# A change to a kernel

A Trainium2 kernel in Tile. Each change is traced through the code before it is run; then its result is given, and at the end why.

## The inputs

From the reference program:

~~~python
D_MODEL = 1024
BATCH = 1
SEQ = 256
DEPTH = 1
D_MIX = D_MODEL
ATT_WIDTH = D_MIX // 2
RET_WIDTH = D_MIX - ATT_WIDTH
ATT_HEADS = 8
ATT_KV_HEADS = 2
ATT_HEAD_DIM = ATT_WIDTH // ATT_HEADS
IDX_HEADS = 4
IDX_DIM = 64
TOPK_MAX = 256
Q_BLOCK = 128
RET_HEADS = 4
RET_HEAD_DIM = RET_WIDTH // RET_HEADS
RET_CHUNK = 128
ROPE_BASE = 10000.0
N_BUCKETS = 32
MAX_DISTANCE = 128
N_EXPERTS = 32
TOP_K = 4
D_FF = D_MODEL
SWIGLU_ALPHA = 1.702
SWIGLU_LIMIT = 7.0
MOE_BLOCK = 256
LN_EPS = 1e-5
DN_ALPHA = (2 * DEPTH) ** 0.25
DN_BETA = (8 * DEPTH) ** -0.25
IN_SPLITS = (ATT_WIDTH, ATT_KV_HEADS * ATT_HEAD_DIM, ATT_KV_HEADS * ATT_HEAD_DIM,
             IDX_HEADS * IDX_DIM, IDX_DIM, IDX_HEADS,
             RET_WIDTH, RET_WIDTH, RET_WIDTH, RET_WIDTH)
D_IN = sum(IN_SPLITS)
kernel_name = "dsa_retention_hybrid_moe_deepnorm"
_drawn_inputs = setup_inputs
def setup_inputs(seed: int = 0) -> dict:
    key = jax.random.key(seed)
    ks = jax.random.split(key, 20)
    f32 = jnp.float32
    D = D_MODEL
    nrm = lambda k, s: jax.random.normal(k, s, f32)
    col_scale = np.ones((D_IN,), np.float32)
    offs = np.concatenate([[0], np.cumsum(IN_SPLITS)])
    for j in (2, 8):
        col_scale[offs[j]:offs[j + 1]] = DN_BETA
    w_in = nrm(ks[3], (DEPTH, D, D_IN)) * D ** -0.5 * jnp.asarray(col_scale)
    return {
        "x": nrm(ks[0], (BATCH, SEQ, D)),
        "c": nrm(ks[1], (BATCH, D)),
        "rel_bias": nrm(ks[2], (N_BUCKETS, ATT_HEADS)) * 0.5,
        "w_ada": nrm(ks[4], (DEPTH, D, 6 * D)) * D ** -0.5 * 0.2,
        "b_ada": nrm(ks[5], (DEPTH, 6 * D)) * 0.01,
        "w_in": w_in,
        "ret_norm_g": 1.0 + 0.05 * nrm(ks[6], (DEPTH, RET_WIDTH)),
        "w_out": nrm(ks[7], (DEPTH, D_MIX, D)) * D_MIX ** -0.5 * DN_BETA,
        "ln1_g": 1.0 + 0.05 * nrm(ks[8], (DEPTH, D)),
        "ln1_b": 0.01 * nrm(ks[9], (DEPTH, D)),
        "w_router": nrm(ks[10], (DEPTH, D, N_EXPERTS)) * D ** -0.5,
        "b_router": 0.01 * nrm(ks[11], (DEPTH, N_EXPERTS)),
        "w_gate_up": nrm(ks[12], (DEPTH, N_EXPERTS, D, 2 * D_FF)) * D ** -0.5 * DN_BETA,
        "b_gate_up": 0.01 * nrm(ks[13], (DEPTH, N_EXPERTS, 2 * D_FF)),
        "w_down": nrm(ks[14], (DEPTH, N_EXPERTS, D_FF, D)) * D_FF ** -0.5 * DN_BETA,
        "b_down": 0.01 * nrm(ks[15], (DEPTH, N_EXPERTS, D)),
        "ln2_g": 1.0 + 0.05 * nrm(ks[16], (DEPTH, D)),
        "ln2_b": 0.01 * nrm(ks[17], (DEPTH, D)),
    }
def setup_inputs(seed=0):
    import zlib
    import numpy as np
    out = dict(_drawn_inputs(seed))
    spreads = {}
    factors = {'b_ada': 4.021,
     'ret_norm_g': 4.169,
     'ln1_b': 4.172,
     'b_router': 7.644,
     'b_gate_up': 25.749,
     'b_down': 8.0,
     'ln2_b': 5.761,
     'rel_bias': 2.757}
    for name, (base, spread) in spreads.items():
        noise = np.random.default_rng([zlib.crc32(name.encode()), seed]).standard_normal(out[name].shape)
        drawn = base * np.exp(spread * noise) if base else spread * noise
        out[name] = __import__('jax').numpy.asarray(drawn.astype(out[name].dtype))
    for name, factor in factors.items():
        out[name] = (out[name] * factor).astype(out[name].dtype)
    return out
~~~

## The kernel

This version passes the check below. Parts that the changes do not touch are left out, as marked.

~~~python
import math
from contextlib import ExitStack
import numpy as np
import concourse.bass as bass
import concourse.tile as tile
from concourse import mybir
F32 = mybir.dt.float32
F32R = mybir.dt.float32r
I32 = mybir.dt.int32
AF = mybir.ActivationFunctionType
OP = mybir.AluOpType
AX = mybir.AxisListType
SEQ, D, H = 256, 1024, 8
E, FF, CAP = 32, 1024, 64
NEG, PICKED, PAD = -1.0e30, -3.0e38, 3.0e38
ALPHA = 2.0 ** 0.25
EPS = 1e-5
RING = 6
MODS = 2
SPLIT = 192
ROUNDS = 19
def constants():
    f = np.float32
    i = np.arange(128)
    ident = np.eye(128, dtype=f)
    flip = ident[::-1].copy()
    below = (i[:, None] < i[None, :]).astype(f)
    acausal = np.where(i[None, :] > i[:, None], f(NEG), f(0))
    inv = (f(1.0) / (f(10000.0) ** (np.arange(0, 128, 2, dtype=f) / f(128)))).astype(f)
    ang = (np.arange(SEQ, dtype=f)[:, None] * inv[None, :]).astype(f).T
    cos = np.concatenate([np.cos(ang), np.cos(ang)]).astype(f)
    sin = np.concatenate([np.sin(ang), -np.sin(ang)]).astype(f)
    cst = np.concatenate([ident, flip, below, acausal, cos, sin], 1)
    u = 255 - np.arange(384)
    n = np.maximum(u, 0)
    nf = np.maximum(n, 1).astype(f)
    large = 16 + (np.log(nf / f(16)) / f(math.log(8.0)) * f(16)).astype(np.int32)
    bucket = np.where(n < 16, n, np.minimum(large, 31))
    hot = np.zeros((33, 384), f)
    hot[bucket, np.arange(384)] = 1
    hot[:, u < 0] = 0
    hot[32, u < 0] = 1
    lg = np.log(1.0 - 2.0 ** (-5.0 - np.arange(4)))
    dec = np.zeros((1, 4 * 384))
    for h in range(4):
        dec[0, h * 384:h * 384 + 256] = np.exp(lg[h] * np.arange(256)) * 128 ** -0.5
        dec[0, h * 384 + 256:(h + 1) * 384] = np.exp(-lg[h] * i)
    return {"cst": cst.astype(f), "hot": hot, "dec": dec.astype(f)}
def layer(ctx, tc, t, out):
    nc = tc.nc
    V, A, G, T = nc.vector, nc.scalar, nc.gpsimd, nc.tensor
    keep = ctx.enter_context(tc.tile_pool(name="keep", bufs=1))
    ring = ctx.enter_context(tc.tile_pool(name="ring", bufs=RING))
    psum = ctx.enter_context(tc.tile_pool(name="psum", bufs=2, space=bass.MemoryType.PSUM))
    dram = ctx.enter_context(tc.tile_pool(name="dram", bufs=1, space=bass.MemoryType.DRAM))
    pre = ExitStack()
    wk = pre.enter_context(tc.tile_pool(name="wk", bufs=1))
    def ps(tag, shape=(128, 512), name=None):
        return psum.tile(list(shape), F32, name=name or "ps_" + tag, tag=tag, bufs=4 if tag == "g" else 2)
    def mm(o, l, r, start=True, stop=True):
        T.matmul(o, l, r, start=start, stop=stop)
    def sb(name, *shape, pool=None, dt=F32, bufs=1, tag=None):
        return (pool or wk).tile(list(shape), dt, name=name, tag=tag or name, bufs=bufs)
    load = nc.sync.dma_start
    small = A.dma_start
    def spare(name, i, dt=F32):
        return ring.tile([128, 2048], dt, name=name, tag=f"x{i}", bufs=1)
    def rtile():
        return ring.tile([128, 2048], F32, name="w", tag="w", bufs=RING)
# ... lines 70 to 72 left out
    ident = sb("ident", 128, 128, pool=keep)
    small(out=ident, in_=t["cst"][:, 0:128])
    c8 = sb("c8", 8, 128)
    small(out=c8, in_=t["c"].rearrange("o (k p) -> (o k) p", p=128))
    rel = sb("rel", 33, H)
    V.memset(rel[32:33], NEG)
    small(out=rel[0:32], in_=t["rel_bias"])
    hot = scr7[0:33, 0, 0:384]
    small(out=hot, in_=t["hot"])
    ones = sb("ones", 128, 128, pool=keep)
    G.memset(ones, 1.0)
    slots = sb("slots", 128, CAP, pool=keep)
    G.iota(slots, pattern=[[1, CAP]], base=1, channel_multiplier=0, allow_small_or_imprecise_dtypes=True)
    epsc = sb("epsc", 128, 1, pool=keep)
    G.memset(epsc, EPS)
    sg = sb("sg", 8, 128)
# ... lines 89 to 94 left out
    def mod_bias(part):
        b_ada[part] = sb("b_ada", 128, 512)
        G.memset(b_ada[part], 0.0)
        small(out=b_ada[part][0:128:32], in_=t["b_ada"][0, part * 2048:(part + 1) * 2048].rearrange("(a b) -> a b", b=512))
    def mod_step(part, k):
        if k == 0:
            mods[part] = ps("s", name="pm")
        pm = mods[part]
        w = rtile()
        load(out=w, in_=t["w_ada"][0, k * 128:(k + 1) * 128, part * 2048:(part + 1) * 2048])
        for j in range(4):
            mm(pm[32 * j:32 * j + 32], cT[:, k], w[:, j * 512:(j + 1) * 512], k == 0, k == 7)
    def mod_row(part):
        row = sb("modrow", 128, 512, pool=keep)
        V.tensor_add(row, mods[part], b_ada[part])
        return row
    def mod_cols(row, lo, n):
        pt = ps("t", (128, 4, 128), name="pmt")
        for b in range(4):
            T.transpose(pt[:, b], row[:, b * 128:(b + 1) * 128], ident)
        col = sb(f"mc{lo}{n}", 128, n, 4, bufs=2)
        V.tensor_copy(col, pt.rearrange("p b (j q) -> p j b q", q=32)[:, lo:lo + n, :, 0])
        return col
    def bcast_row(dst, row, j, add):
        pb = ps("t", name="pb")
        mm(pb, ident[:, 32 * j:32 * j + 1].to_broadcast([128, 128]), row)
        V.tensor_scalar(dst, pb, add, None, op0=OP.add)
    mod_bias(0)
    pf = ps("t")
    mm(pf[0:8, 0:384], rel, hot)
    f8 = scr7[0:8, 1, 0:384]
    V.tensor_copy(f8, pf[0:8, 0:384])
    fd = dram.tile([8, 384], F32, name="fd")
    nc.gpsimd.dma_start(out=fd, in_=f8)
    hank = sb("hank", 128, H, 256, tag="k8a")
    fap = fd[:]
    nc.gpsimd.dma_start(out=hank, in_=bass.AP(tensor=fap.tensor, offset=fap.offset, ap=[[1, 128], [384, H], [1, 256]]))
    dec = scr9[0:1, 0:1536]
    small(out=dec, in_=t["dec"])
    decay = scr8[:, 0:1024].rearrange("p (h c) -> p h c", h=4)
    for h in range(4):
# ... lines 136 to 141 left out
    small(out=ret_g, in_=t["ret_norm_g"])
# ... lines 143 to 147 left out
    small(out=ln8[0:8], in_=t["ln1_g"].rearrange("o (k p) -> (o k) p", p=128))
    small(out=ln8[8:16], in_=t["ln1_b"].rearrange("o (k p) -> (o k) p", p=128))
# ... lines 150 to 154 left out
    small(out=cst, in_=t["cst"][:, 128:1024])
# ... lines 156 to 158 left out
    for k in range(8):
        mod_step(0, k)
        if k in (3, 4):
            xs = sb(f"x{k - 3}", 128, D)
            load(out=xs, in_=t["x"][0, (k - 3) * 128:(k - 2) * 128, :])
            xn.append(xs)
    xT = []
    for b in range(8):
        if b % 2 == 0:
            xT.append(ps("g", (128, 2, 256), name="xT"))
        for s in range(2):
            T.transpose(xT[b // 2][:, b % 2, s * 128:(s + 1) * 128], xn[s][:, b * 128:(b + 1) * 128], ident)
    bias = sb("bias", 128, H, 256, pool=keep, tag="nn")
# ... lines 172 to 175 left out
    row = mod_row(0)
# ... lines 177 to 183 left out
        src = xT[b // 2][:, b % 2]
# ... lines 185 to 187 left out
        A.activation(f, src, AF.Identity, bias=sha[:, b:b + 1], scale=sc1[:, b:b + 1])
# ... lines 189 to 191 left out
    def mod_next(n=1):
        for p, k in queue[:n]:
            mod_step(p, k)
        del queue[:n]
# ... lines 196 to 201 left out
        for src, dst in views:
# ... lines 203 to 205 left out
    def w_in(c0, n):
        w = rtile()
        wv = w[:, 0:8 * n].rearrange("p (k c) -> p k c", k=8)
        load(out=wv, in_=t["w_in"][0, :, c0:c0 + n].rearrange("(k p) c -> p k c", p=128))
        hi, lo = split(w, [(w[:, 0:8 * n], lambda d: d[:, 0:8 * n])])
        return [d[:, 0:8 * n].rearrange("p (k c) -> p k c", k=8) for d in (hi, lo)]
    def w_in_q(r):
# ... lines 213 to 220 left out
        return [d.rearrange("p (b k c) -> p b k c", b=2, k=8) for d in (hi, lo)]
    def proj_t(po, w, c0, m):
        hi, lo = w
        for k in range(8):
            mm(po, hi[:, k, c0:c0 + m], hh[:, k], k == 0, False)
            mm(po, hi[:, k, c0:c0 + m], hl[:, k], False, False)
        for k in range(8):
            mm(po, lo[:, k, c0:c0 + m], hh[:, k], False, k == 7)
    def proj_n(po, w, s):
        hi, lo = w
        ss = slice(s * 128, (s + 1) * 128)
# ... lines 232 to 280 left out
        V.tensor_scalar(sc, sc, PICKED, NEG, op0=OP.not_equal, op1=OP.mult)
# ... lines 282 to 303 left out
        for b2 in range(2):
# ... lines 305 to 371 left out
        po = ps("g", (128, 2, 256), name="po")
# ... lines 373 to 378 left out
    at = scr9[:, 0:1536].rearrange("p (h c) -> p h c", h=4)
# ... lines 380 to 388 left out
    cl = sb("cl", 128, 8, 256, dt=F32R, tag="k8c")
    def cat(k, src):
        A.activation(ch[:, k:k + 2], src, AF.Copy)
        V.tensor_sub(cl[:, k:k + 2], src, ch[:, k:k + 2].bitcast(F32))
# ... lines 393 to 395 left out
    for s in range(2):
        po = ps("g", (128, 4, 128), name="po")
# ... lines 398 to 406 left out
        sd = sb("sd", 128, 4, bufs=2)
        A.activation(sd, mv[:, :, 1], AF.Sqrt, bias=epsc)
        V.reciprocal(sd, sd)
        for h in range(4):
            V.tensor_scalar(rn[:, s, h * 128:(h + 1) * 128], po[:, h], mv[:, h, 0:1], sd[:, h:h + 1],
                            op0=OP.subtract, op1=OP.mult)
        V.tensor_mul(rn[:, s], rn[:, s], gr[:, s])
    nn = sb("nn", 128, 2, D, pool=keep, tag="nn")
    mod_bias(1)
    rowb = mod_row(1)
    mod_bias(2)
# ... lines 418 to 423 left out
    small(out=w_rt, in_=t["w_router"][0].rearrange("(k p) e -> p k e", p=128))
    b_rt = sb("b_rt", 1, E)
    small(out=b_rt, in_=t["b_router"])
    wo = []
    for r in range(0, 4, 2):
        w = rtile()
        wv = w.rearrange("p (b c) -> p b c", b=2)
        for g in range(2):
            load(out=wv[64 * g:64 * g + 64],
                 in_=t["w_out"][0, 256 * g + 64 * r:256 * g + 64 * (r + 2), :].rearrange("(b p) c -> p b c", p=64))
        wo.append(w)
    for h in range(0, 4, 2):
        w = rtile()
        load(out=w.rearrange("p (b c) -> p b c", b=2), in_=t["w_out"][0, 512 + 128 * h:512 + 128 * (h + 2), :]
             .rearrange("(b p) c -> p b c", p=128))
        wo.append(w)
    b_gu = sb("b_gu", 128, 512, pool=keep)
    small(out=b_gu, in_=t["b_gate_up"][0].rearrange("e (a b) -> (e a) b", b=512))
    rows_ = sb("rows_", 128, 512, pool=keep)
    b_dn = rows_[0:64]
    small(out=b_dn, in_=t["b_down"][0].rearrange("e (a b) -> (e a) b", b=512))
    for i, n in enumerate(("ln1_g", "ln1_b", "ln2_g", "ln2_b")):
        small(out=rows_[64 + 2 * i:66 + 2 * i], in_=t[n].rearrange("o (a b) -> (o a) b", b=512))
    rowc = mod_row(2)
    cc = mod_cols(rowc, 0, 2)
    ha = sb("ha", 128, 8, pool=keep)
    hb = sb("hb", 128, 8, pool=keep)
    tmp8 = sb("tmp8", 128, 8)
    V.tensor_scalar(tmp8, cc.rearrange("p a b -> p (a b)"), 1.0, None, op0=OP.add)
# ... lines 453 to 457 left out
    def out_proj(ks, s, j):
        ss, js = slice(s * 128, (s + 1) * 128), slice(j * 512, (j + 1) * 512)
        for k in ks:
            hi, lo = [d.rearrange("p (b c) -> p b c", b=2)[:, k % 2, js] for d in wos[k // 2]]
            mm(pz[s][j], ch[:, k, ss], hi, k == 0, False)
            mm(pz[s][j], cl[:, k, ss], hi, False, False)
            mm(pz[s][j], ch[:, k, ss], lo, False, k == 7)
    def out_all(k2):
        for s in range(2):
            for j in range(2):
                out_proj((2 * k2, 2 * k2 + 1), s, j)
    def split_wo(k2):
        wos.append(split(wo[k2], [(wo[k2], lambda d: d)]))
# ... lines 471 to 497 left out
    G.memset(lgt[:, :, 0:4], PAD)
    top = sb("top", 128, 2, 8, pool=keep)
    rest = sb("rest", 128, 2, 36, pool=keep)
    msk = sb("msk", 128, 2, E, pool=keep)
    for s in range(2):
        st = sb("lst", 128, 2, 6, bufs=2)
        pr = ps("s")
        z = nn[:, s]
        for j in range(2):
            js = slice(j * 512, (j + 1) * 512)
            out_proj((6, 7), s, j)
            V.tensor_mul(z[:, js], pz[s][j], ga[:, js])
            V.scalar_tensor_tensor(z[:, js], xn[s][:, js], ALPHA, z[:, js], op0=OP.mult, op1=OP.add)
            pn = ps("t", (128, 4, 128), name="pn")
            for b in range(4):
                T.transpose(pn[:, b], z[:, j * 512 + b * 128:j * 512 + (b + 1) * 128], ident)
# ... lines 514 to 521 left out
        sd = sb("lsd", 128, 2, bufs=2)
# ... lines 523 to 525 left out
        lraw = sb("lraw", 128, E, bufs=2)
        V.scalar_tensor_tensor(lraw, sums[:, 0], sd[:, 1:2], pr[:, 0:E], op0=OP.mult, op1=OP.add)
        V.scalar_tensor_tensor(lgt[:, s, 4:36], lraw, sd[:, 0:1], sums[:, 1], op0=OP.mult, op1=OP.add)
        V.max(top[:, s], lgt[:, s])
        V.match_replace(rest[:, s], top[:, s], lgt[:, s], PICKED)
        V.tensor_scalar(msk[:, s], rest[:, s, 4:36], PICKED, None, op0=OP.is_equal)
        V.tensor_mul(sd[:, 1:2], sd[:, 0:1], sd[:, 1:2])
        A.activation(z, z, AF.Identity, bias=sd[:, 1:2], scale=sd[:, 0:1])
    prk = ps("s", (128, 2, 256), name="prk")
    mm(prk[:, 0, 0:E], below, msk[:, 0])
    mm(prk[:, 1, 0:E], ones, msk[:, 0], True, False)
    mm(prk[:, 1, 0:E], below, msk[:, 1], False, True)
    rk = sb("rk", 128, 2, E, pool=keep)
    V.scalar_tensor_tensor(rk, prk[:, :, 0:E], 1.0, msk, op0=OP.add, op1=OP.mult)
    gate = sb("gate", 128, 2, E, pool=keep)
    def finish_routing():
        nv0 = sb("nv0", 128, 2, pool=keep)
        den = sb("den", 128, 2, pool=keep)
        V.tensor_scalar(nv0, top[:, :, 4], -1.0, None, op0=OP.mult)
        for s in range(2):
            A.activation(gate[:, s], lgt[:, s, 4:36], AF.Exp, bias=nv0[:, s:s + 1], scale=1.0)
            V.scalar_tensor_tensor(gate[:, s], gate[:, s], 1.0, msk[:, s], op0=OP.mult, op1=OP.mult,
                                   accum_out=den[:, s:s + 1])
        V.reciprocal(den, den)
        for s in range(2):
            V.tensor_scalar(gate[:, s], gate[:, s], den[:, s:s + 1], None, op0=OP.mult)
        V.scalar_tensor_tensor(late, rk, float(CAP) + 0.5, gate, op0=OP.is_gt, op1=OP.mult)
        nc.gpsimd.dma_start(out=late_d.rearrange("(s p) e -> p s e", p=128), in_=late)
        most = sb("most", 128, 1, pool=keep)
        V.tensor_reduce(most, rk, axis=AX.XY, op=OP.max)
        pm = ps("s")
        T.transpose(pm[0:1, 0:128], most, ident)
        V.tensor_reduce(most[0:1], pm[0:1, 0:128], axis=AX.X, op=OP.max)
        V.tensor_scalar(over, most[0:1], float(CAP) + 0.5, None, op0=OP.is_gt)
    late = sb("late", 128, 2, E, pool=keep)
    late_d = dram.tile([256, E], F32, name="late_d")
    over = sb("over", 1, 1, pool=keep, dt=I32)
    gf = sb("gf", 128, D, pool=keep)
    pre.close()
    mk = ctx.enter_context(tc.tile_pool(name="mk", bufs=2))
    acc = mk.tile([128, 2, D], F32, name="acc", bufs=1)
    def half_row(r, i, j, scale):
        pb = ps("s", name="pb")
        mm(pb, ident[64:72, 64 + 2 * i + j:65 + 2 * i + j].to_broadcast([8, 128]), rows_[64:72])
        A.activation(r[:, j * 512:(j + 1) * 512], pb, AF.Copy, scale=scale)
    def residual():
        g = mk.tile([128, D], F32, name="ln1g", tag="y")
        b = mk.tile([128, D], F32, name="ln1b", tag="ylast", bufs=1)
        for j in range(2):
            half_row(g, 0, j, ALPHA)
            half_row(b, 1, j, ALPHA)
        for s in range(2):
            G.tensor_mul(acc[:, s], nn[:, s], g)
            G.tensor_add(acc[:, s], acc[:, s], b)
    nslot = [0]
    def slot():
        i = nslot[0]
        nslot[0] += 1
        order = ("w", "w", 0, 1, 8, 7, "w", "w", 9, 6, 10, "w", "w", 2, 3, 4, 5)
        if i < ROUNDS * len(order):
            x = order[i % len(order)]
        else:
            x = [x for x in order if x != 10][(i - ROUNDS * len(order)) % (len(order) - 1)]
        return rtile() if x == "w" else spare("w", x)
    def load_up(e):
        ws = []
        for k in range(8):
            w = slot()
            load(out=w, in_=t["w_gate_up"][0, e, k * 128:(k + 1) * 128, :])
            ws.append(w)
        return ws
    def load_down(e):
        ws = []
        for i in range(4):
            w = slot().rearrange("p (j c) -> p j c", j=2)
            load(out=w, in_=down_rows(e, i))
            ws.append(w)
        return ws
    def load_down_last(e):
        ws = [slot().rearrange("p (j c) -> p j c", j=2) for _ in range(4)]
        for c in range(2):
            cs = slice(c * 512, (c + 1) * 512)
            for i in range(4):
                for js in ((slice(0, 1), slice(1, 2)) if c == 1 and i == 3 else (slice(0, 2),)):
                    load(out=ws[i][:, js, cs], in_=down_rows(e, i)[:, js, cs])
        return ws
    def down_rows(e, i):
        return t["w_down"][0, e, i * 256:(i + 1) * 256, :].rearrange("(p j) c -> p j c", j=2)
    def dispatch(pair):
        e = 2 * pair
        oh = mk.tile([128, 2, 2, CAP], F32, name="oh")
        for s in range(2):
            V.tensor_tensor(oh[:, s], slots[:, None, :].to_broadcast([128, 2, CAP]),
                            rk[:, s, e:e + 2, None].to_broadcast([128, 2, CAP]), op=OP.is_equal)
        xe = mk.tile([128, 8, 128], F32, name="xe")
        for b4 in range(0, 8, 4):
            pg = ps("t", (128, 4, 128), name="pg")
            for b in range(4):
                i = b4 + b
                for s in range(2):
                    mm(pg[:, b], nn[:, s, i * 128:(i + 1) * 128], oh[:, s].rearrange("p e c -> p (e c)"),
                       s == 0, s == 1)
            for b in range(4):
                i = b4 + b
                if b % 2 == 0:
                    V.tensor_scalar(xe[:, i], pg[:, b], ha[:, i:i + 1], hb[:, i:i + 1], op0=OP.mult, op1=OP.add)
                else:
                    A.activation(xe[:, i], pg[:, b], AF.Identity, bias=hb[:, i:i + 1], scale=ha[:, i:i + 1])
        return xe, oh
    def weigh(pair, oh):
        e = 2 * pair
        for s in range(2):
            V.tensor_tensor(oh[:, s], oh[:, s], gate[:, s, e:e + 2, None].to_broadcast([128, 2, CAP]), op=OP.mult)
        po = ps("t", name="pohT")
        for s in range(2):
            T.transpose(po[:, s * 128:(s + 1) * 128], oh[:, s].rearrange("p e c -> p (e c)"), ident)
        ohT = mk.tile([128, 256], F32, name="ohT")
        A.activation(ohT, po[:, 0:256], AF.Copy)
        return ohT
    def swiglu(act, pg, pu):
        g = mk.tile([128, 512], F32, name="sw_g")
        s = mk.tile([128, 512], F32, name="sw_s", bufs=1)
        u = mk.tile([128, 512], F32, name="sw_u")
        V.tensor_scalar(g, pg, 7.0, None, op0=OP.min)
        A.activation(s, g, AF.Sigmoid, scale=1.702)
        V.tensor_scalar(u, pu, 7.0, -7.0, op0=OP.min, op1=OP.max)
        V.tensor_mul(g, g, s)
        act = u if act is None else act
        V.scalar_tensor_tensor(act, u, 1.0, g, op0=OP.add, op1=OP.mult)
        return act
    def up(e, xe, ws):
        pg, pu = ps("g", name="pgate"), ps("g", name="pup")
        x0 = (e % 2) * CAP
        for q, p_ in ((0, pg), (2, pu)):
            for c in range(2):
                r = 4 * e + q + c
                mm(p_[64 * c:64 * c + 64], ident[:, r:r + 1].to_broadcast([128, CAP]), b_gu, True, False)
        for k in range(8):
            w = ws[k]
            for q, p_ in ((0, pg), (2, pu)):
                for c in range(2):
                    mm(p_[64 * c:64 * c + 64], xe[:, k, x0:x0 + CAP], w[:, (q + c) * 512:(q + c + 1) * 512],
                       False, k == 7)
        act = mk.tile([128, 512], F32, name="act")
        swiglu(act, pg, pu)
        return act
    def act_t(act, aT):
        pa = ps("t", (128, 4, 128), name="pact")
        for i in range(2):
            for j in range(2):
                T.transpose(pa[:, 2 * i + j], act[:, 256 * i + j:256 * i + j + 255:2], ident)
        A.activation(aT, pa, AF.Copy)
        return aT
    def down_bias(py, e):
        for c in range(2):
            r = 2 * e + c
            mm(py[64 * c:64 * c + 64], ident[0:64, r:r + 1].to_broadcast([64, CAP]), b_dn, True, False)
    def down_part(py, aT, w, i):
        for j in range(2):
            a = aT[:, 2 * (i % 2) + j, 64 * (i // 2):64 * (i // 2) + 64]
            for c in range(2):
                mm(py[64 * c:64 * c + 64], a, w[:, j, c * 512:(c + 1) * 512], False, i == 3 and j == 1)
    def down_out(py, e, y):
        o = (e % 2) * CAP
        for c in range(2):
            V.tensor_mul(y[o:o + CAP, c], py[64 * c:64 * c + 64], gf[64 * c:64 * c + 64, c * 512:(c + 1) * 512])
    def down(e, act, y, ws):
        aT = act_t(act, mk.tile([128, 4, 128], F32, name="aT"))
        py = ps("s", name="py")
        down_bias(py, e)
        for i in range(4):
            down_part(py, aT, ws[i], i)
        down_out(py, e, y)
    def scatter(y, ohT):
        for s in range(2):
            for c in range(2):
                p_ = ps("s", name="psc")
                mm(p_, ohT[:, s * 128:(s + 1) * 128], y[:, c])
                o = acc[:, s, c * 512:(c + 1) * 512]
                V.tensor_add(o, o, p_)
    def overflow():
        with tc.For_i(0, E) as e:
            bgd = rows_[96:102]
            nc.sync.dma_start(out=bgd[0:4], in_=t["b_gate_up"][0, bass.ds(e, 1), :].rearrange("e (a b) -> (e a) b", b=512))
            nc.sync.dma_start(out=bgd[4:6], in_=t["b_down"][0, bass.ds(e, 1), :].rearrange("e (a b) -> (e a) b", b=512))
            gc = mk.tile([128, 2], F32, name="ov_gc", bufs=1)
            nc.sync.dma_start(out=gc, in_=late_d.rearrange("(s p) e -> p s e", p=128)[:, :, bass.ds(e, 1)]
                              .rearrange("p s e -> p (s e)"))
            for s in range(2):
                h2T = mk.tile([128, 8, 128], F32, name="h2T", tag="y")
                wt = mk.tile([128, 2, 512], F32, name="ov_w", tag="y")
                for b4 in range(0, 8, 4):
                    pn = ps("t", (128, 4, 128), name="pn")
                    for b in range(4):
                        i = b4 + b
                        T.transpose(pn[:, b], nn[:, s, i * 128:(i + 1) * 128], ident)
                        V.tensor_scalar(h2T[:, i], pn[:, b], ha[:, i:i + 1], hb[:, i:i + 1], op0=OP.mult, op1=OP.add)
                p4 = [ps("g", name="ov_p") for _ in range(4)]
                for k in range(8):
                    for q in range(4):
                        w = wt[:, q % 2]
                        nc.sync.dma_start(out=w, in_=t["w_gate_up"][0, bass.ds(e, 1), k * 128:(k + 1) * 128,
                                                                    q * 512:(q + 1) * 512].rearrange("e p c -> p (e c)"))
                        mm(p4[q], h2T[:, k], w, k == 0, False)
                for q in range(4):
                    mm(p4[q], ident[96:102, 96 + q:97 + q].to_broadcast([6, 128]), bgd, False, True)
                acts = [swiglu(None, p4[c], p4[2 + c]) for c in range(2)]
                for c in range(2):
                    act_t(acts[c], acts[c].rearrange("p (i c) -> p i c", i=4))
                py = [ps("s", name="py") for _ in range(2)]
                for i in range(4):
                    for j in range(2):
                        a = acts[i // 2][:, 128 * (2 * (i % 2) + j):128 * (2 * (i % 2) + j) + 128]
                        for c in range(2):
                            w = wt[:, c]
                            nc.sync.dma_start(out=w, in_=t["w_down"][0, bass.ds(e, 1), i * 256:(i + 1) * 256,
                                                                     c * 512:(c + 1) * 512]
                                              .rearrange("e (p j) c -> p (e j) c", j=2)[:, j])
                            mm(py[c], a, w, i == 0 and j == 0, False)
                for c in range(2):
                    mm(py[c], ident[96:102, 100 + c:101 + c].to_broadcast([6, 128]), bgd, False, True)
                    tm = mk.tile([128, 512], F32, name="sw_g")
                    V.tensor_mul(tm, py[c], gf[:, c * 512:(c + 1) * 512])
                    o = acc[:, s, c * 512:(c + 1) * 512]
                    V.scalar_tensor_tensor(o, tm, gc[:, s:s + 1], o, op0=OP.mult, op1=OP.add)
    xe, oh = dispatch(0)
    for j in range(2):
        bcast_row(gf[:, j * 512:(j + 1) * 512], rowc, 2 + j, 1.0)
    finish_routing()
    ohT = weigh(0, oh)
    acts, ys = {}, {}
    for e in range(E - 1):
        if e == E - 4:
            ln2 = spare("ln2", 10).rearrange("p (i c) -> p i c", i=2)
            g2, b2 = ln2[:, 0], ln2[:, 1]
            for i in range(4):
                half_row(ln2[:, i // 2], 2 + i // 2, i % 2, 1.0)
        wu = load_up(e)
        wd = load_down(e - 1) if e else None
        if e % 2 == 0:
            y = mk.tile([128, 2, 512], F32, name="y", **({"tag": "ylast", "bufs": 1} if e == E - 2 else {}))
        acts[e] = up(e, xe, wu), y, ohT
        if e == 0:
            residual()
        if e % 2 == 1:
            xe, oh = dispatch(e // 2 + 1)
            ohT = weigh(e // 2 + 1, oh)
        if e:
            a, yp, op = acts.pop(e - 1)
            down(e - 1, a, yp, wd)
            if e % 2 == 0:
                scatter(yp, op)
    wu = load_up(E - 1)
    wd = load_down(E - 2)
    wl = load_down_last(E - 1)
    act, y, ohT = acts.pop(E - 2)
    r = nc.values_load(over[0:1, 0:1], min_val=0, max_val=1)
    with tc.If(r > 0):
        overflow()
    ctx.enter_context(tc.manual_schedule())
    st = [mk.tile([128, 2, 6], F32, name="fst") for _ in range(2)]
    mv = mk.tile([128, 2, 2], F32, name="fmv")
    sd = mk.tile([128, 2, 2], F32, name="fsd")
    qs = [slice(64 * q, 64 * q + 64) for q in range(2)]
    halves = [slice(0, 512), slice(512, 1024)]
    def quarter(c, q):
        return slice(c * 512 + q * 256, c * 512 + q * 256 + 256)
    def last_bias(c):
        py = ps("s", name="py")
        row = 2 * (E - 1) + c
        for q in range(2):
            mm(py[qs[q], 0:256], ident[0:64, row:row + 1].to_broadcast([64, CAP]), b_dn[:, quarter(0, q)], True, False)
        return py
    def last_part(c, i):
        for j in range(2):
            for q in range(2):
                mm(pl[c][qs[q], 0:256], aT[1][:, 2 * (i % 2) + j, 64 * (i // 2):64 * (i // 2) + 64],
                   wl[i][:, j, quarter(c, q)], False, i == 3 and j == 1)
    def last_out(c):
        for q in range(2):
            V.tensor_mul(y[CAP:, c, quarter(0, q)], pl[c][qs[q], 0:256], gf[qs[q], quarter(c, q)])
    p1 = [None, None]
    def x1(s, c):
        return p1[s] if c else acc[:, s, halves[0]]
    def x1_acc(s):
        p1[s] = ps("g", name="p1")
        mm(p1[s], ident, acc[:, s, halves[1]], True, False)
    def x1_scatter(s, c):
        if c:
            mm(p1[s], ohT[:, s * 128:(s + 1) * 128], y[:, 1], False, True)
        else:
            p0 = ps("g", name="p0")
            mm(p0, ohT[:, s * 128:(s + 1) * 128], y[:, 0])
            V.tensor_add(x1(s, 0), x1(s, 0), p0)
        V.bn_stats(st[s][:, c], x1(s, c))
    def norm(s, c, lo=0, hi=512):
        o, cs = acc[:, s, c * 512 + lo:c * 512 + hi], slice(c * 512 + lo, c * 512 + hi)
        V.scalar_tensor_tensor(o, x1(s, c)[:, lo:hi], mv[:, s, 0:1], g2[:, cs], op0=OP.subtract, op1=OP.mult)
        V.scalar_tensor_tensor(o, o, sd[:, s, 0:1], b2[:, cs], op0=OP.mult, op1=OP.add)
    def norm_pool(s, c, lo=0, hi=512):
        o, cs = acc[:, s, c * 512 + lo:c * 512 + hi], slice(c * 512 + lo, c * 512 + hi)
        A.activation(o, x1(s, c)[:, lo:hi], AF.Identity, bias=sd[:, s, 1:2], scale=sd[:, s, 0:1])
        G.tensor_mul(o, o, g2[:, cs])
        G.tensor_add(o, o, b2[:, cs])
    def spread(s):
        V.reciprocal(sd[:, s, 0:1], sd[:, s, 0:1])
        V.scalar_tensor_tensor(sd[:, s, 1:2], mv[:, s, 0:1], -1.0, sd[:, s, 0:1], op0=OP.mult, op1=OP.mult)
    def store(s, c, queue):
        queue.dma_start(out=out[0, s * 128:(s + 1) * 128, halves[c]], in_=acc[:, s, halves[c]])
    aT = [mk.tile([128, 4, 128], F32, name="aT") for _ in range(2)]
    act_t(act, aT[0])
    act = up(E - 1, xe, wu)
    py = ps("s", name="py")
    down_bias(py, E - 2)
    for i in range(4):
        down_part(py, aT[0], wd[i], i)
        if i == 0:
            act_t(act, aT[1])
# ... lines 844 to 875 left out
_INS = ["x", "c", "rel_bias", "w_ada", "b_ada", "w_in", "ret_norm_g", "w_out", "ln1_g", "ln1_b", "w_router",
        "b_router", "w_gate_up", "b_gate_up", "w_down", "b_down", "ln2_g", "ln2_b"]
def kernel(**inputs):
    import concourse.bacc as bacc
    from concourse.bass_utils import run_bass_kernel_spmd
    nc = bacc.Bacc("TRN2", target_bir_lowering=False, num_devices=1)
    arrays = {f"in_{n}": np.ascontiguousarray(inputs[n]) for n in _INS}
    arrays.update({f"in_{n}": a for n, a in constants().items()})
    aps = {n[3:]: nc.dram_tensor(n, a.shape, mybir.dt.from_np(a.dtype), kind="ExternalInput").ap()
           for n, a in arrays.items()}
    out = nc.dram_tensor("out_0", (1, SEQ, D), F32, kind="ExternalOutput").ap()
    with tile.TileContext(nc) as tc:
        with ExitStack() as ctx:
            layer(ctx, tc, aps, out)
    r = run_bass_kernel_spmd(nc, [arrays], core_ids=[0])
    return r.results[0]["out_0"]
~~~

## The check

Each version is built for the chip and then run in the instruction-level simulator with its race detector on. The run must end, and the outputs must be finite and agree with the reference within bounds. A version can fail by a data race, a semaphore race, a deadlock, NaN or inf, wrong values, a read of memory that it has not written, or a refusal by the build. The simulator fills memory that was never written with NaN and refuses most reads of bytes that still belong to an earlier tile. Tile gives a tile its slot at its first write; tiles of one tag take their slots in the order in which the code first writes them, while other ready work may be reordered; a deadlock over slots is found when the kernel is built.

## Change 1, to the kernel above

~~~diff
--- before.py
+++ after.py
@@ -6,6 +6,7 @@
 from concourse import mybir
 F32 = mybir.dt.float32
 F32R = mybir.dt.float32r
+BF16 = mybir.dt.bfloat16
 I32 = mybir.dt.int32
 AF = mybir.ActivationFunctionType
 OP = mybir.AluOpType
@@ -79,6 +80,11 @@
     small(out=rel[0:32], in_=t["rel_bias"])
     hot = scr7[0:33, 0, 0:384]
     small(out=hot, in_=t["hot"])
+    ident_r = sb("ident_r", 128, 128, pool=keep, dt=F32R)
+    V.tensor_copy(ident_r, ident)
+    pick = sb("pick", 96, 32, pool=keep, dt=BF16)
+    V.tensor_add(pick, ident[0:96, 0:32], ident[0:96, 32:64])
+    V.tensor_add(pick, pick, ident[0:96, 64:96])
     ones = sb("ones", 128, 128, pool=keep)
     G.memset(ones, 1.0)
     slots = sb("slots", 128, CAP, pool=keep)
@@ -125,10 +131,10 @@
     f8 = scr7[0:8, 1, 0:384]
     V.tensor_copy(f8, pf[0:8, 0:384])
     fd = dram.tile([8, 384], F32, name="fd")
-    nc.gpsimd.dma_start(out=fd, in_=f8)
+    small(out=fd, in_=f8)
     hank = sb("hank", 128, H, 256, tag="k8a")
     fap = fd[:]
-    nc.gpsimd.dma_start(out=hank, in_=bass.AP(tensor=fap.tensor, offset=fap.offset, ap=[[1, 128], [384, H], [1, 256]]))
+    small(out=hank, in_=bass.AP(tensor=fap.tensor, offset=fap.offset, ap=[[1, 128], [384, H], [1, 256]]))
     dec = scr9[0:1, 0:1536]
     small(out=dec, in_=t["dec"])
     decay = scr8[:, 0:1024].rearrange("p (h c) -> p h c", h=4)
@@ -159,7 +165,7 @@
     for k in range(8):
         mod_step(0, k)
         if k in (3, 4):
-            xs = sb(f"x{k - 3}", 128, D)
+            xs = sb(f"x{k - 3}", 128, D, pool=keep)
             load(out=xs, in_=t["x"][0, (k - 3) * 128:(k - 2) * 128, :])
             xn.append(xs)
     xT = []
@@ -411,7 +417,9 @@
             V.tensor_scalar(rn[:, s, h * 128:(h + 1) * 128], po[:, h], mv[:, h, 0:1], sd[:, h:h + 1],
                             op0=OP.subtract, op1=OP.mult)
         V.tensor_mul(rn[:, s], rn[:, s], gr[:, s])
-    nn = sb("nn", 128, 2, D, pool=keep, tag="nn")
+    acc = sb("acc", 128, 2, D, pool=keep, tag="nn")
+    nh = sb("nh", 128, 2, D, pool=keep, dt=F32R)
+    nl = []
     mod_bias(1)
     rowb = mod_row(1)
     mod_bias(2)
@@ -437,11 +445,22 @@
         load(out=w.rearrange("p (b c) -> p b c", b=2), in_=t["w_out"][0, 512 + 128 * h:512 + 128 * (h + 2), :]
              .rearrange("(b p) c -> p b c", p=128))
         wo.append(w)
-    b_gu = sb("b_gu", 128, 512, pool=keep)
-    small(out=b_gu, in_=t["b_gate_up"][0].rearrange("e (a b) -> (e a) b", b=512))
+    def bias_rows(name, src):
+        raw = sb("braw", 96, 512, bufs=1)
+        for o in range(0, 96, 32):
+            small(out=raw[o:o + 32], in_=src)
+        b = sb(name, 96, 512, pool=keep, dt=BF16)
+        A.activation(b, raw, AF.Copy)
+        for o in (64, 32):
+            V.tensor_sub(raw[0:o], raw[0:o], b[0:o])
+            V.tensor_copy(b[0:o], raw[0:o])
+        return b
+    b_gu = [bias_rows(f"b_gu{h}", t["b_gate_up"][0, 8 * h:8 * h + 8].rearrange("e (a b) -> (e a) b", b=512))
+            for h in range(4)]
+    b_dn = [bias_rows(f"b_dn{h}", t["b_down"][0, 16 * h:16 * h + 16].rearrange("e (a b) -> (e a) b", b=512))
+            for h in range(2)]
     rows_ = sb("rows_", 128, 512, pool=keep)
-    b_dn = rows_[0:64]
-    small(out=b_dn, in_=t["b_down"][0].rearrange("e (a b) -> (e a) b", b=512))
+    small(out=rows_[0:2], in_=t["b_down"][0, E - 1:E].rearrange("e (a b) -> (e a) b", b=512))
     for i, n in enumerate(("ln1_g", "ln1_b", "ln2_g", "ln2_b")):
         small(out=rows_[64 + 2 * i:66 + 2 * i], in_=t[n].rearrange("o (a b) -> (o a) b", b=512))
     rowc = mod_row(2)
@@ -502,7 +521,7 @@
     for s in range(2):
         st = sb("lst", 128, 2, 6, bufs=2)
         pr = ps("s")
-        z = nn[:, s]
+        z = acc[:, s]
         for j in range(2):
             js = slice(j * 512, (j + 1) * 512)
             out_proj((6, 7), s, j)
@@ -530,7 +549,10 @@
         V.match_replace(rest[:, s], top[:, s], lgt[:, s], PICKED)
         V.tensor_scalar(msk[:, s], rest[:, s, 4:36], PICKED, None, op0=OP.is_equal)
         V.tensor_mul(sd[:, 1:2], sd[:, 0:1], sd[:, 1:2])
-        A.activation(z, z, AF.Identity, bias=sd[:, 1:2], scale=sd[:, 0:1])
+        A.activation(nh[:, s], z, AF.Identity, bias=sd[:, 1:2], scale=sd[:, 0:1])
+        V.tensor_scalar(z, z, sd[:, 0:1], sd[:, 1:2], op0=OP.mult, op1=OP.add)
+        nl.append(sb(f"nl{s}", 128, D, pool=keep, dt=F32R, tag=f"x{s}"))
+        V.tensor_sub(nl[s], z, nh[:, s].bitcast(F32))
     prk = ps("s", (128, 2, 256), name="prk")
     mm(prk[:, 0, 0:E], below, msk[:, 0])
     mm(prk[:, 1, 0:E], ones, msk[:, 0], True, False)
@@ -549,33 +571,35 @@
         V.reciprocal(den, den)
         for s in range(2):
             V.tensor_scalar(gate[:, s], gate[:, s], den[:, s:s + 1], None, op0=OP.mult)
+        V.tensor_copy(ghl[:, :, :, 0], gate)
+        V.tensor_sub(ghl[:, :, :, 1], gate, ghl[:, :, :, 0].bitcast(F32))
         V.scalar_tensor_tensor(late, rk, float(CAP) + 0.5, gate, op0=OP.is_gt, op1=OP.mult)
-        nc.gpsimd.dma_start(out=late_d.rearrange("(s p) e -> p s e", p=128), in_=late)
+        small(out=late_d.rearrange("(s p) e -> p s e", p=128), in_=late)
         most = sb("most", 128, 1, pool=keep)
         V.tensor_reduce(most, rk, axis=AX.XY, op=OP.max)
         pm = ps("s")
         T.transpose(pm[0:1, 0:128], most, ident)
         V.tensor_reduce(most[0:1], pm[0:1, 0:128], axis=AX.X, op=OP.max)
         V.tensor_scalar(over, most[0:1], float(CAP) + 0.5, None, op0=OP.is_gt)
+    ghl = sb("ghl", 128, 2, E, 2, pool=keep, dt=F32R)
     late = sb("late", 128, 2, E, pool=keep)
     late_d = dram.tile([256, E], F32, name="late_d")
     over = sb("over", 1, 1, pool=keep, dt=I32)
     gf = sb("gf", 128, D, pool=keep)
     pre.close()
     mk = ctx.enter_context(tc.tile_pool(name="mk", bufs=2))
-    acc = mk.tile([128, 2, D], F32, name="acc", bufs=1)
     def half_row(r, i, j, scale):
         pb = ps("s", name="pb")
         mm(pb, ident[64:72, 64 + 2 * i + j:65 + 2 * i + j].to_broadcast([8, 128]), rows_[64:72])
         A.activation(r[:, j * 512:(j + 1) * 512], pb, AF.Copy, scale=scale)
     def residual():
-        g = mk.tile([128, D], F32, name="ln1g", tag="y")
-        b = mk.tile([128, D], F32, name="ln1b", tag="ylast", bufs=1)
+        g = mk.tile([128, D], F32, name="ln1g", tag="y", bufs=1)
+        b = mk.tile([128, D], F32, name="ln1b", tag="yh", bufs=1)
         for j in range(2):
             half_row(g, 0, j, ALPHA)
             half_row(b, 1, j, ALPHA)
         for s in range(2):
-            G.tensor_mul(acc[:, s], nn[:, s], g)
+            G.tensor_mul(acc[:, s], acc[:, s], g)
             G.tensor_add(acc[:, s], acc[:, s], b)
     nslot = [0]
     def slot():
@@ -611,46 +635,58 @@
         return ws
     def down_rows(e, i):
         return t["w_down"][0, e, i * 256:(i + 1) * 256, :].rearrange("(p j) c -> p j c", j=2)
-    def dispatch(pair):
-        e = 2 * pair
-        oh = mk.tile([128, 2, 2, CAP], F32, name="oh")
+    def dispatch(quad):
+        e = 4 * quad
+        oh = mk.tile([128, 2, 4, CAP], F32R, name="oh", bufs=1)
         for s in range(2):
-            V.tensor_tensor(oh[:, s], slots[:, None, :].to_broadcast([128, 2, CAP]),
-                            rk[:, s, e:e + 2, None].to_broadcast([128, 2, CAP]), op=OP.is_equal)
-        xe = mk.tile([128, 8, 128], F32, name="xe")
-        for b4 in range(0, 8, 4):
-            pg = ps("t", (128, 4, 128), name="pg")
-            for b in range(4):
-                i = b4 + b
+            V.tensor_tensor(oh[:, s], slots[:, None, :].to_broadcast([128, 4, CAP]),
+                            rk[:, s, e:e + 4, None].to_broadcast([128, 4, CAP]), op=OP.is_equal)
+        xes = [mk.tile([128, 8, 128], F32, name="xe", bufs=3) for _ in range(2)]
+        for b2 in range(0, 8, 2):
+            pg = ps("t", (128, 2, 256), name="pg")
+            for b in range(2):
+                i = b2 + b
                 for s in range(2):
-                    mm(pg[:, b], nn[:, s, i * 128:(i + 1) * 128], oh[:, s].rearrange("p e c -> p (e c)"),
-                       s == 0, s == 1)
-            for b in range(4):
-                i = b4 + b
-                if b % 2 == 0:
-                    V.tensor_scalar(xe[:, i], pg[:, b], ha[:, i:i + 1], hb[:, i:i + 1], op0=OP.mult, op1=OP.add)
-                else:
-                    A.activation(xe[:, i], pg[:, b], AF.Identity, bias=hb[:, i:i + 1], scale=ha[:, i:i + 1])
-        return xe, oh
-    def weigh(pair, oh):
-        e = 2 * pair
-        for s in range(2):
-            V.tensor_tensor(oh[:, s], oh[:, s], gate[:, s, e:e + 2, None].to_broadcast([128, 2, CAP]), op=OP.mult)
-        po = ps("t", name="pohT")
-        for s in range(2):
-            T.transpose(po[:, s * 128:(s + 1) * 128], oh[:, s].rearrange("p e c -> p (e c)"), ident)
-        ohT = mk.tile([128, 256], F32, name="ohT")
-        A.activation(ohT, po[:, 0:256], AF.Copy)
-        return ohT
+                    for n in (nh[:, s], nl[s]):
+                        mm(pg[:, b], n[:, i * 128:(i + 1) * 128], oh[:, s].rearrange("p e c -> p (e c)"),
+                           s == 0 and n is not nl[s], s == 1 and n is nl[s])
+            for b in range(2):
+                i = b2 + b
+                for h, xe in enumerate(xes):
+                    src = pg[:, b, 128 * h:128 * h + 128]
+                    if h == 0:
+                        V.tensor_scalar(xe[:, i], src, ha[:, i:i + 1], hb[:, i:i + 1], op0=OP.mult, op1=OP.add)
+                    else:
+                        A.activation(xe[:, i], src, AF.Identity, bias=hb[:, i:i + 1], scale=ha[:, i:i + 1])
+        return xes, oh
+    def weigh(quad, oh):
+        e = 4 * quad
+        ohTs, gss = [], []
+        for h in range(2):
+            po = ps("t", name="pohT")
+            for s in range(2):
+                T.transpose(po[:, s * 128:(s + 1) * 128], oh[:, s, 2 * h:2 * h + 2].rearrange("p e c -> p (e c)")
+                            .bitcast(F32), ident)
+            for s in range(2):
+                mm(po[:, 256:260], oh[:, s, 2 * h:2 * h + 2].rearrange("p e c -> p (e c)"),
+                   ghl[:, s, e + 2 * h:e + 2 * h + 2].rearrange("p e c -> p (e c)"), s == 0, s == 1)
+            ohT = mk.tile([128, 256], F32R, name="ohT", bufs=3)
+            A.activation(ohT, po[:, 0:256], AF.Copy)
+            gs = mk.tile([128, 1], F32, name="gs", bufs=3)
+            for o in range(2):
+                p_ = slice(64 * o, 64 * o + 64)
+                V.tensor_reduce(gs[p_], po[p_, 256 + 2 * o:258 + 2 * o], axis=AX.X, op=OP.add)
+            ohTs.append(ohT)
+            gss.append(gs)
+        return ohTs, gss
     def swiglu(act, pg, pu):
         g = mk.tile([128, 512], F32, name="sw_g")
-        s = mk.tile([128, 512], F32, name="sw_s", bufs=1)
-        u = mk.tile([128, 512], F32, name="sw_u")
+        s = act
+        u = mk.tile([128, 512], F32, name="sw_u", bufs=1)
         V.tensor_scalar(g, pg, 7.0, None, op0=OP.min)
         A.activation(s, g, AF.Sigmoid, scale=1.702)
         V.tensor_scalar(u, pu, 7.0, -7.0, op0=OP.min, op1=OP.max)
         V.tensor_mul(g, g, s)
-        act = u if act is None else act
         V.scalar_tensor_tensor(act, u, 1.0, g, op0=OP.add, op1=OP.mult)
         return act
     def up(e, xe, ws):
@@ -658,8 +694,8 @@
         x0 = (e % 2) * CAP
         for q, p_ in ((0, pg), (2, pu)):
             for c in range(2):
-                r = 4 * e + q + c
-                mm(p_[64 * c:64 * c + 64], ident[:, r:r + 1].to_broadcast([128, CAP]), b_gu, True, False)
+                r = (4 * e + q + c) % 32
+                mm(p_[64 * c:64 * c + 64], pick[:, r:r + 1].to_broadcast([96, CAP]), b_gu[e // 8], True, False)
         for k in range(8):
             w = ws[k]
             for q, p_ in ((0, pg), (2, pu)):
@@ -678,8 +714,8 @@
         return aT
     def down_bias(py, e):
         for c in range(2):
-            r = 2 * e + c
-            mm(py[64 * c:64 * c + 64], ident[0:64, r:r + 1].to_broadcast([64, CAP]), b_dn, True, False)
+            r = (2 * e + c) % 32
+            mm(py[64 * c:64 * c + 64], pick[:, r:r + 1].to_broadcast([96, CAP]), b_dn[e // 16], True, False)
     def down_part(py, aT, w, i):
         for j in range(2):
             a = aT[:, 2 * (i % 2) + j, 64 * (i // 2):64 * (i // 2) + 64]
@@ -696,11 +732,20 @@
         for i in range(4):
             down_part(py, aT, ws[i], i)
         down_out(py, e, y)
-    def scatter(y, ohT):
+    def parts(y, gs):
+        yh = mk.tile([128, 2, 512], F32R, name="yh", bufs=1)
+        yl = mk.tile([128, 2, 512], F32R, name="yl", bufs=1)
+        A.activation(yh, y, AF.Copy, scale=gs)
+        V.scalar_tensor_tensor(yl, y, gs, yh.bitcast(F32), op0=OP.mult, op1=OP.subtract)
+        return yh, yl
+    def scatter(y, op):
+        ohT, gs = op
+        yh, yl = parts(y, gs)
         for s in range(2):
             for c in range(2):
                 p_ = ps("s", name="psc")
-                mm(p_, ohT[:, s * 128:(s + 1) * 128], y[:, c])
+                mm(p_, ohT[:, s * 128:(s + 1) * 128], yh[:, c], True, False)
+                mm(p_, ohT[:, s * 128:(s + 1) * 128], yl[:, c], False, True)
                 o = acc[:, s, c * 512:(c + 1) * 512]
                 V.tensor_add(o, o, p_)
     def overflow():
@@ -712,13 +757,14 @@
             nc.sync.dma_start(out=gc, in_=late_d.rearrange("(s p) e -> p s e", p=128)[:, :, bass.ds(e, 1)]
                               .rearrange("p s e -> p (s e)"))
             for s in range(2):
-                h2T = mk.tile([128, 8, 128], F32, name="h2T", tag="y")
-                wt = mk.tile([128, 2, 512], F32, name="ov_w", tag="y")
+                h2T = mk.tile([128, 8, 128], F32, name="h2T", tag="y", bufs=1)
+                wt = mk.tile([128, 2, 512], F32, name="ov_w", tag="yl", bufs=1)
                 for b4 in range(0, 8, 4):
                     pn = ps("t", (128, 4, 128), name="pn")
                     for b in range(4):
                         i = b4 + b
-                        T.transpose(pn[:, b], nn[:, s, i * 128:(i + 1) * 128], ident)
+                        mm(pn[:, b], nh[:, s, i * 128:(i + 1) * 128], ident_r, True, False)
+                        mm(pn[:, b], nl[s][:, i * 128:(i + 1) * 128], ident_r, False, True)
                         V.tensor_scalar(h2T[:, i], pn[:, b], ha[:, i:i + 1], hb[:, i:i + 1], op0=OP.mult, op1=OP.add)
                 p4 = [ps("g", name="ov_p") for _ in range(4)]
                 for k in range(8):
@@ -729,7 +775,8 @@
                         mm(p4[q], h2T[:, k], w, k == 0, False)
                 for q in range(4):
                     mm(p4[q], ident[96:102, 96 + q:97 + q].to_broadcast([6, 128]), bgd, False, True)
-                acts = [swiglu(None, p4[c], p4[2 + c]) for c in range(2)]
+                ov_a = mk.tile([128, 2, 512], F32, name="ov_a", tag="yh", bufs=1)
+                acts = [swiglu(ov_a[:, c], p4[c], p4[2 + c]) for c in range(2)]
                 for c in range(2):
                     act_t(acts[c], acts[c].rearrange("p (i c) -> p i c", i=4))
                 py = [ps("s", name="py") for _ in range(2)]
@@ -748,12 +795,12 @@
                     V.tensor_mul(tm, py[c], gf[:, c * 512:(c + 1) * 512])
                     o = acc[:, s, c * 512:(c + 1) * 512]
                     V.scalar_tensor_tensor(o, tm, gc[:, s:s + 1], o, op0=OP.mult, op1=OP.add)
-    xe, oh = dispatch(0)
+    xes, oh = dispatch(0)
     for j in range(2):
         bcast_row(gf[:, j * 512:(j + 1) * 512], rowc, 2 + j, 1.0)
     finish_routing()
-    ohT = weigh(0, oh)
-    acts, ys = {}, {}
+    ohTs, gss = weigh(0, oh)
+    acts = {}
     for e in range(E - 1):
         if e == E - 4:
             ln2 = spare("ln2", 10).rearrange("p (i c) -> p i c", i=2)
@@ -762,26 +809,30 @@
                 half_row(ln2[:, i // 2], 2 + i // 2, i % 2, 1.0)
         wu = load_up(e)
         wd = load_down(e - 1) if e else None
-        if e % 2 == 0:
-            y = mk.tile([128, 2, 512], F32, name="y", **({"tag": "ylast", "bufs": 1} if e == E - 2 else {}))
-        acts[e] = up(e, xe, wu), y, ohT
+        h = e // 2 % 2
+        acts[e] = up(e, xes[h], wu), (ohTs[h], gss[h])
         if e == 0:
             residual()
-        if e % 2 == 1:
-            xe, oh = dispatch(e // 2 + 1)
-            ohT = weigh(e // 2 + 1, oh)
+        if e % 4 == 3:
+            xes, oh = dispatch(e // 4 + 1)
+            ohTs, gss = weigh(e // 4 + 1, oh)
         if e:
-            a, yp, op = acts.pop(e - 1)
-            down(e - 1, a, yp, wd)
+            a, op = acts.pop(e - 1)
+            if e % 2 == 1:
+                y = mk.tile([128, 2, 512], F32, name="y", bufs=1)
+            down(e - 1, a, y, wd)
             if e % 2 == 0:
-                scatter(yp, op)
+                scatter(y, op)
     wu = load_up(E - 1)
     wd = load_down(E - 2)
     wl = load_down_last(E - 1)
-    act, y, ohT = acts.pop(E - 2)
+    act, (ohT, gs) = acts.pop(E - 2)
     r = nc.values_load(over[0:1, 0:1], min_val=0, max_val=1)
     with tc.If(r > 0):
         overflow()
+    y = mk.tile([128, 2, 512], F32, name="y", bufs=1)
+    yh = mk.tile([128, 2, 512], F32R, name="yh", bufs=1)
+    yl = mk.tile([128, 2, 512], F32R, name="yl", bufs=1)
     ctx.enter_context(tc.manual_schedule())
     st = [mk.tile([128, 2, 6], F32, name="fst") for _ in range(2)]
     mv = mk.tile([128, 2, 2], F32, name="fmv")
@@ -792,9 +843,8 @@
         return slice(c * 512 + q * 256, c * 512 + q * 256 + 256)
     def last_bias(c):
         py = ps("s", name="py")
-        row = 2 * (E - 1) + c
         for q in range(2):
-            mm(py[qs[q], 0:256], ident[0:64, row:row + 1].to_broadcast([64, CAP]), b_dn[:, quarter(0, q)], True, False)
+            mm(py[qs[q], 0:256], ident[0:2, c:c + 1].to_broadcast([2, CAP]), rows_[0:2, quarter(0, q)], True, False)
         return py
     def last_part(c, i):
         for j in range(2):
@@ -804,6 +854,8 @@
     def last_out(c):
         for q in range(2):
             V.tensor_mul(y[CAP:, c, quarter(0, q)], pl[c][qs[q], 0:256], gf[qs[q], quarter(c, q)])
+        A.activation(yh[:, c], y[:, c], AF.Copy, scale=gs)
+        V.scalar_tensor_tensor(yl[:, c], y[:, c], gs, yh[:, c].bitcast(F32), op0=OP.mult, op1=OP.subtract)
     p1 = [None, None]
     def x1(s, c):
         return p1[s] if c else acc[:, s, halves[0]]
@@ -811,12 +863,11 @@
         p1[s] = ps("g", name="p1")
         mm(p1[s], ident, acc[:, s, halves[1]], True, False)
     def x1_scatter(s, c):
-        if c:
-            mm(p1[s], ohT[:, s * 128:(s + 1) * 128], y[:, 1], False, True)
-        else:
-            p0 = ps("g", name="p0")
-            mm(p0, ohT[:, s * 128:(s + 1) * 128], y[:, 0])
-            V.tensor_add(x1(s, 0), x1(s, 0), p0)
+        p_ = p1[s] if c else ps("g", name="p0")
+        for y_ in (yh, yl):
+            mm(p_, ohT[:, s * 128:(s + 1) * 128], y_[:, c], not c and y_ is yh, y_ is yl)
+        if not c:
+            V.tensor_add(x1(s, 0), x1(s, 0), p_)
         V.bn_stats(st[s][:, c], x1(s, c))
     def norm(s, c, lo=0, hi=512):
         o, cs = acc[:, s, c * 512 + lo:c * 512 + hi], slice(c * 512 + lo, c * 512 + hi)
@@ -834,7 +885,7 @@
         queue.dma_start(out=out[0, s * 128:(s + 1) * 128, halves[c]], in_=acc[:, s, halves[c]])
     aT = [mk.tile([128, 4, 128], F32, name="aT") for _ in range(2)]
     act_t(act, aT[0])
-    act = up(E - 1, xe, wu)
+    act = up(E - 1, xes[1], wu)
     py = ps("s", name="py")
     down_bias(py, E - 2)
     for i in range(4):
@@ -878,7 +929,7 @@
 def kernel(**inputs):
     import concourse.bacc as bacc
     from concourse.bass_utils import run_bass_kernel_spmd
-    nc = bacc.Bacc("TRN2", target_bir_lowering=False, num_devices=1)
+    nc = bacc.Bacc("TRN2", target_bir_lowering=False, num_devices=1, dynamic_dma_scratch_size=1024)
     arrays = {f"in_{n}": np.ascontiguousarray(inputs[n]) for n in _INS}
     arrays.update({f"in_{n}": a for n, a in constants().items()})
     aps = {n[3:]: nc.dram_tensor(n, a.shape, mybir.dt.from_np(a.dtype), kind="ExternalInput").ap()
~~~

### Trace

1. Hunks in order.
- `BF16`; `ident_r` (keep, F32R); `pick` [96,32] bf16 (keep).
- `fd`, `hank` DMAs move from GpSimd to the ACT queue.
- `x0`, `x1` move to keep.
- `nn` becomes `acc` (tag "nn"); new `nh` [128,2,1024] F32R.
- `bias_rows`: `braw` (wk, bufs=1), six bf16 [96,512] tiles; `rows_[0:2]` holds expert 31's down bias.
- Normalised rows go to `nh`, `acc`, `nl0/1` (tags x0, x1).
- `ghl` hi/lo gates; `late_d` DMA on ACT.
- `residual`: tags y, yh with bufs=1, in place on `acc`.
- `dispatch`/`weigh` per four experts: `oh` bufs=1; `xe`, `ohT`, `gs` bufs=3.
- `swiglu`: `s = act`, `sw_u` bufs=1.
- Bias matmuls through `pick`.
- `parts`/`scatter`: yh, yl.
- `overflow`: tags y, yl, yh.
- Main loop, tail, `dynamic_dma_scratch_size=1024`.

2. `pick[p,r]` is 1 where p%32==r. All inputs start at partition 0. `braw` holds three copies of 32 rows. After the ACT copy, `b` = hi everywhere. o=64: `raw[0:64]` = residual, `b[0:64]` = mid. o=32: `raw[0:32]` = residual minus mid, `b[0:32]` = lo. The column sum is lo+mid+hi. In `up`, e=9, q=2, c=1: r=39%32=7, tile `b_gu[1]`, local expert 1, chunk 3, row 4+3=7. In `down_bias`, e=17, c=1: r=35%32=3, `b_dn[1]`, local expert 1, row 3. Both operands are bf16 with K=96; later matmuls add with start False onto set bits. `braw` readers never need the next `braw`, so no cycle forms.

3. Does any left-out line still name `nn` or the old `b_dn`? The diff has no hunk there; proj_n, rotary, softmax, split, w_in_q and lines 844 to 875 are left out and are not guessed at. `acc` takes the slot `nn` took, first written by `V.tensor_mul(z[:, js], ...)` at the same place.

4. Is `nl{s}` written while `xn[s]` is live? Its tag is x{s}, bufs=1, keep. The printed last read of `xn[s]` is the `scalar_tensor_tensor` with `ALPHA` at j=1 of the same s, before `V.tensor_sub(nl[s], ...)`. The ring pool's x0, x1 tags belong to another pool. ACT reads `z` into `nh` before VectorE overwrites it; Tile tracks that write-after-read. `nh+nl` equals VectorE's normalised z.

5. `dispatch`: `pg` [128,2,256] fp32 is 2048 bytes, one bank. For b: s=0 `nh` start, s=0 `nl`, s=1 `nh`, s=1 `nl` stop. The tests use `n is nl[s]`, a stable object. Group b=1 starts after b=0 has ended; the Trainium skill, "PSUM — Partial Sum Buffer", says a first matmul clears bits, not data, and "TensorE: Matmul & The Clock Gate" says matmuls complete in program order. Columns 0:128 are experts e, e+1 (`xes[0]`), 128:256 are e+2, e+3; `x0 = (e % 2) * CAP` fits. All F32R operands come from engine writes into F32R tiles, with 128 output partitions.

6. `weigh`: transposes fill columns 0:256; the group at 256:260 starts with s=0 and leaves that data intact. Row (o, slot), columns (expert, hi/lo): partitions 64·o read 256+2o:258+2o, the hi and lo of expert o. Empty slots get 0. `ghl` is allocated before `finish_routing()` is called and written there before `weigh(0)`. The moving operand has 4 columns in F32R; the Trainium skill does not say whether that width is restricted, so this stays a build risk.

7. Can three `xe` slots deadlock? dispatch(0) writes A0, A1. At e=3, after `up(3)`, dispatch(1) writes B0 into the third slot and B1 needs A0's, whose readers `up(0)`, `up(1)` are done. At e=7 C0 takes A1's and C1 takes B0's (`up(4)`, `up(5)`). dispatch(7) runs at e=27; `xes[1]` serves e=30 and 31. Closed.

8. Three `ohT`/`gs` slots: pair k is scattered at e=2k+2. weigh(1) at e=3 writes pairs 2, 3; pair 0 was scattered at e=2, pair 1 is live until e=4. Live: 1, 2, 3, exactly three. weigh(7) at e=27 writes 14, 15 with 13 live and 12 scattered at e=26. Every release needed stands earlier in the code. `oh` bufs=1 is last read in the previous `weigh`.

9. Tag y, bufs=1: `ln1g` is written and read at e=0; the first `y` is written in `down(0)` at e=1, so it only follows GpSimd's reads. `y` allocated at e=1 takes expert 0 in partitions 0:64, expert 1 at e=2 in 64:128, then `scatter`. The last loop `y` (e=29) is scattered at e=30. Both halves are written before `parts` reads. Tag yh: `ln1b` at e=0, first `yh` at e=2. `op` at e=2 belongs to expert 1, h=0, pair 0: correct. Scaling by `gs` per slot partition replaces the weighted one-hot.

10. Does `residual` race with the scatter or corrupt later dispatches? These read `nh`/`nl`, never `acc`. The in-place multiply precedes the first `V.tensor_add(o, o, p_)` in code, and Tile orders the two.

11. `swiglu` with `s = act`: sigmoid writes `act`, `g*=s` reads it, the last op overwrites it. Tag act has two slots: `up(e)` needs act(e-2), read in `down(e-2)` at trip e-1. In the tail `act_t(act, aT[0])` precedes `up(31)`.

12. `overflow`: at the If no y, yh or yl tile is live, since the tail's three are first written after it. Per s: one `h2T` (y), `wt` (yl), `ov_a` (yh); s=1 follows the readers of s=0, all earlier in code. `mm(pn, nh, ident_r)` gives nh transposed, plus nl. Both `sw_g` slots free within `swiglu`.

13. Tail: `rows_[0:2]` is loaded; `ident[0:2, c]` picks half c with K=2. `last_out` reads all of `y[:, c]`, so expert 30's `down_out` must precede; that call sits in left-out lines, and Tile's order follows the code there. `x1_scatter` c=0: start on yh, stop on yl; c=1: adds onto `x1_acc`.

14. Space, KiB per partition. Ring: 6×8 + 11×8 = 136. Keep grows by ident_r 0.5, x 8, nh 8, bias tiles 6, ghl 0.5, less `b_gu` 2: about 21. Printed keep total about 41. New mk: y, yh, yl 12; oh 2; xe 12; ohT 3; sw_g 4; sw_u 2; act 4; aT 4: about 43. Sum about 220 against 224−1 = 223, with left-out keep tiles uncounted, so bytes cannot be completed. Check against the old version: keep 20, mk about 47 (acc 8, y 8, ylast 4, oh 2, xe 8, ohT 2, swiglu 10, act 4, aT 4 gives 50), total 206 against 208. Growth is 21−7 = 14 against 15 gained, so the expert phase fits by the same margin or better. The early phase: keep +21, wk −8+2, net about +15.1 against +15; wk's total cannot be formed, so this remains open. All printed GpSimd DMAs are moved off, matching the smaller scratch.

15. No certain fault was found. Open risks are build refusals: early-phase space and the 4-column F32R matmul. The riskiest new access is the `nl{s}` write over `xn[s]`'s slot, closed by `tag=f"x{s}"` after the last printed read. The forecast is a pass.

Verdict before the run: it passes the check (chance of passing: 66 in 100).

### Result

The version passed the check. It also gave the right result on a Trainium2 chip.

## Why change 1 passed

A near version deadlocked:

~~~text
DeadlockException: Deadlock detected!
Tile sw_s_5947 (needed by I-5829, BassTileConditionalBlock from kernel.py::831) is waiting for a slot of tag 'act' of pool 'mk' (bufs=2); only 1 of that tag's slots is held (by act_5722), but this control-flow block can't start until as many are free as its body uses.
If the tiles on a line above must be live at the same time, raise bufs= for their tag or give some of them another tag.
  line 938, in kernel: with tile.TileContext(nc) as tc:
~~~

From that version to this one:

~~~diff
--- before.py
+++ after.py
@@ -682,5 +682,5 @@
     def swiglu(act, pg, pu):
         g = mk.tile([128, 512], F32, name="sw_g")
-        s = mk.tile([128, 512], F32, name="sw_s", tag="act") if act is None else act
+        s = act
         u = mk.tile([128, 512], F32, name="sw_u", bufs=1)
         V.tensor_scalar(g, pg, 7.0, None, op0=OP.min)
@@ -688,5 +688,4 @@
         V.tensor_scalar(u, pu, 7.0, -7.0, op0=OP.min, op1=OP.max)
         V.tensor_mul(g, g, s)
-        act = u if act is None else act
         V.scalar_tensor_tensor(act, u, 1.0, g, op0=OP.add, op1=OP.mult)
         return act
@@ -777,5 +776,6 @@
                 for q in range(4):
                     mm(p4[q], ident[96:102, 96 + q:97 + q].to_broadcast([6, 128]), bgd, False, True)
-                acts = [swiglu(None, p4[c], p4[2 + c]) for c in range(2)]
+                ov_a = mk.tile([128, 2, 512], F32, name="ov_a", tag="yh", bufs=1)
+                acts = [swiglu(ov_a[:, c], p4[c], p4[2 + c]) for c in range(2)]
                 for c in range(2):
                     act_t(acts[c], acts[c].rearrange("p (i c) -> p i c", i=4))
~~~

The weak place is the `tc.If(r > 0)` block. Expert 30's activation tile, from `act, (ohT, gs) = acts.pop(E - 2)`, is written before the block and read after it, in `act_t(act, aT[0])`. One of the two slots of tag `act` is therefore held across the block.

The deciding rule comes from the message, not from a skill page: a control-flow block cannot start until as many slots of a tag are free as its body uses. In the near version `swiglu(None, ...)` took `sw_s` with `tag="act"`, four tiles per expert trip (two `s`, two `c`). I-5829 waited for a slot for `sw_s_5947` while `act_5722`, likely expert 30's tile, held one. Its reader `act_t(act, aT[0])` first-writes a tile of tag `t`, as the block does before it, and tiles of one tag are first written in code order, so the reader cannot go ahead of the block and the wait never ends.

The passing version takes no `act` tile inside the block. `s = act` writes the sigmoid into the caller's tile, and `overflow` supplies `ov_a` with `tag="yh", bufs=1`. That slot is free: the last loop `yh` is read in the scatter at e=30, and the tail's `yh` is first written after the block. The kernel before the change was protected by `sw_s` having its own tag.

The near version also returned both results in the single `sw_u` slot through `act = u if act is None else act`.

The trace in hindsight. Step 12 decided it: tags y, yl and yh are free at the If. Step 11 never noted that expert 30's `act` is held across the block, and step 15 ranked the `nl{s}` write as riskiest instead.

Step 14 is false at "mk about 47": its own items, 8+8+4+2+8+2+10+4+4, give 50, the value its total of 206 uses.

Steps 3, 4 and 13 rested on left-out lines. Step 14's limit of 223 guessed the meaning of `dynamic_dma_scratch_size=1024`. The build and the chip run settle both open doubts: the early phase fits, and the 4-column F32R matmul is accepted and gives right values.

To carry over. When a change moves tiles inside a `tc.If` body onto shared pool tags, list each tag the body allocates and check for a tile of that tag that is written before the block and read after it. Such a tile holds its slot unless its reader can be scheduled ahead of the block, and the block does not start until as many slots are free as its body uses.
